# A change to a kernel

A Trainium2 kernel in raw Bass. Each change is traced through the code before it is run; then its result is given, and at the end why.

## The inputs

From the reference program:

~~~python
D_MODEL = 1024
BATCH = 1
SEQ = 256
DEPTH = 1
CHUNK = 64
D_MIX = D_MODEL
CONV_WIDTH = D_MIX // 2
CONV_GROUPS = 8
CONV_K = 3
HGRN_WIDTH = D_MIX - CONV_WIDTH
HGRN_HEADS = 4
HGRN_DK = HGRN_WIDTH // HGRN_HEADS
HGRN_DV = HGRN_WIDTH // HGRN_HEADS
N_PROJ_SLOTS = 7
PROJ_WIDTH = 3 * CONV_WIDTH + 4 * HGRN_WIDTH
MEM_LEN = 256
XATTN_HEADS = 4
XATTN_HEAD_DIM = D_MODEL // XATTN_HEADS
N_GROUPS = 4
EXPERTS_PER_GROUP = 4
N_EXPERTS = N_GROUPS * EXPERTS_PER_GROUP
TOPK_IN_GROUP = 2
D_EXPERT = D_MODEL // 2
EPS = 1e-6
D_RNN = 1344
LRU_BLOCKS = 4
LRU_BLOCK_W = D_RNN // LRU_BLOCKS
CONV_W = 4
LRU_C = 8.0
N_HEADS = 16
HEAD_DIM = 64
N_KV_GROUPS = 4
HEADS_PER_GROUP = N_HEADS // N_KV_GROUPS
CMP_BLOCK = 32
CMP_STRIDE = 16
SEL_BLOCK = 64
N_SELECT = 16
WINDOW = 512
PHI_HIDDEN = 256
Q_BLOCK = 32
SEL_FORCED = 1e4
NEG_INF = -1e30
REL_BUCKETS = 32
REL_MAX_DIST = 128
D_FF = 4 * D_MODEL
NORM_EPS = 1e-6
Q_W = N_HEADS * HEAD_DIM
KV_W = N_KV_GROUPS * HEAD_DIM
def setup_inputs(seed=0):
    out = dict(first_inputs(seed))
    for name, value in second_inputs(seed + 1).items():
        if name != "x":
            out[name + "_2"] = value
    return out
def setup_inputs(seed=0):
    import zlib
    import numpy as np
    out = dict(_drawn_inputs(seed))
    spreads = {}
    factors = {'hgrn_norm': 3.069,
     'xattn_norm': 8.0,
     'mem_norm': 8.0,
     'b_group': 59.445,
     'b_expert': 24.98,
     'gate_a_b_2': 8.0,
     'gate_x_b_2': 5.295,
     'phi_k_pe_2': 8.0,
     'phi_v_pe_2': 3.624,
     'q_norm_2': 8.0,
     'kc_norm_2': 8.0,
     'ks_norm_2': 8.0,
     'kw_norm_2': 8.0,
     'ffn_norm': 5.204}
    for name, (base, spread) in spreads.items():
        noise = np.random.default_rng([zlib.crc32(name.encode()), seed]).standard_normal(out[name].shape)
        drawn = base * np.exp(spread * noise) if base else spread * noise
        out[name] = __import__('jax').numpy.asarray(drawn.astype(out[name].dtype))
    for name, factor in factors.items():
        out[name] = (out[name] * factor).astype(out[name].dtype)
    return out
~~~

## The kernel

This version passes the check below. Parts that the changes do not touch are left out, as marked.

~~~python
from contextlib import ExitStack
import numpy as np
import concourse.bass as bass
from concourse import mybir
F32 = mybir.dt.float32
F32R = mybir.dt.float32r
ALU = mybir.AluOpType
ACT = mybir.ActivationFunctionType
AX = mybir.AxisListType
EPS = 1e-6
SLOT = 2048
RING = 4
# ... lines 13 to 17 left out
STEPS = 14
# ... lines 19 to 38 left out
SOURCE = {key: (place, expert, u) for name in ("gate", "up", "down") for x in range(STEPS) for key, place, expert, u in units_of(name, x)}
MIX_OUT = (2, 3, 0, 1)
def unit_plan():
    p = []
    def add(name, js, parts=128, n=2048):
        for j in js:
            p.append(((name, j), parts, n))
    for t in ("hf", "hq", "hi", "k", "v", "hg", "cc", "cx", "cb"):
        add(t, range(4 if t in ("k", "v") else 2))
# ... lines 48 to 50 left out
    for x in range(STEPS + 1):
        for name in ("gate", "up"):
            if x < STEPS:
                add(name, [key[1] for key, _, _, _ in units_of(name, x)])
        if x > 0:
# ... lines 56 to 64 stand in the diff
    add("out2", range(4))
    add("min", range(2))
    for j in range(1, 8):
# ... lines 68 to 74 left out
CST = [("ident", 128), ("ones", 128), ("nh", 16), ("rev", 128), ("sel", 143), ("scan", 256), ("bdiag", 128),
# ... lines 76 to 85 left out
def spans(table):
    out, at = {}, 0
# ... lines 88 to 91 left out
class Two:
    def __init__(self, f, r):
        self.f, self.r = f, r
    def re(self, how, **k):
        return Two(self.f.rearrange(how, **k), self.r.rearrange(how, **k))
# ... lines 97 to 103 left out
        self.n += 1
        return self.n
SEMS = """l_x0 l_x1 l_c l_cb l_s l_sb l_m l_f l_b l_t l_i l_o l_g w0 w1 w2 w3 w4 w5 w6 w7 w8 w_hi w_lo w_lo0 w_used pe_done c_dve c_act c_pool
# ... lines 107 to 120 stand in the diff
FILL_KV = [("k", j, c) for j in range(4) for c in range(2)] + [("v", 2 * j + u, i) for j in range(2) for u in range(2) for i in range(2)]
FILL_MIX = [(t, j, c) for t in ("hg", "cc", "cx", "cb") for j in range(2) for c in range(2)]
def build(nc, x, mem, cst, sml, bcon, fng, moe, weights, table, out):
    plan = unit_plan()
    at = {key: n for n, (key, _, _) in enumerate(plan)}
    offset_of, end = {}, 0
    for key, parts, w in stored():
        offset_of[key] = end
        end += parts * w
# ... lines 130 to 136 stand in the diff
    last = {}
    for n in range(len(plan)):
        allowed = range(RING + 5) if n in extra else range(RING)
        slot = min(allowed, key=lambda a: (last.get(a, -1), a))
        slots.append(slot)
        before.append(last.get(slot))
# ... lines 143 to 145 left out
    with ExitStack() as ctx:
# ... lines 147 to 151 left out
        def at_word(a, n, parts=128):
            names[0] += 1
            t = [nc.alloc_sbuf_tensor_at(f"{c}{names[0]}", [128, n], d, offset=base + 4 * a) for c, d in (("f", F32), ("r", F32R))]
            return Two(t[0][0:parts, :], t[1][0:parts, :])
# ... lines 156 to 168 left out
        XT = place(2048).re("p (c t) -> p c t", c=8)
        XH = place(2048).re("p (c t) -> p c t", c=8)
# ... lines 171 to 173 left out
        area0 = top[0]
        banks = [ctx.enter_context(nc.psum_tensor(f"bank{i}", [128, 512], F32)) for i in range(8)]
# ... lines 176 to 179 left out
        ident = C("ident")
# ... lines 181 to 258 left out
        ge, oh, pick, o1, o2 = (ex4[:, n] for n in range(5))
# ... lines 260 to 262 left out
        ogi = nc.alloc_sbuf_tensor_at("ogi", [128, 4], mybir.dt.int32, offset=base + 4 * (area0 + area_at[0]))
        room(4)
        HG, HD = ([room(512) for _ in range(2)] for _ in range(2))
        HT_, HTH = ([room2(512).re("p (c s) -> p c s", c=4) for _ in range(2)] for _ in range(2))
        YE, YEH = (room2(1024).re("p (h f) -> p h f", h=2) for _ in range(2))
        area_at[0] = 0
# ... lines 269 to 275 stand in the diff
        later_at = area_at[0]
        XR, XRH = (room2(2048).re("p (c t) -> p c t", c=8) for _ in range(2))
        sqv = XR.f.rearrange("p c t -> p (c t)")
# ... lines 279 to 285 left out
        QK = room(3072)
        QKv = QK.rearrange("p (i h d) -> p i h d", i=2, h=24)
        VS = room(1024).rearrange("p (i s f) -> p i s f", i=2, s=2)
# ... lines 289 to 295 stand in the diff
        PC = PCC[:, 0:1024].rearrange("p (i h c) -> p i h c", i=2, h=16)
# ... lines 297 to 303 stand in the diff
        KDv = KDD.rearrange("p (i s g u d) -> p i s g u d", i=2, s=2, g=4, u=2)
        pe_ = S("pe").rearrange("p (b i) -> p b i", b=2)
        w2 = S("w2").rearrange("p (b f d) -> p b f d", b=2, f=2)
# ... lines 307 to 311 left out
        YB = XNP.re("p (c t) -> p c t", c=8)
        Pb = [QK[:, 768 * a:768 * a + 768] for a in range(4)]
        PTb = [KCN.rearrange("p g u d -> p (g u d)")[:, 0:768], BLP.f[:, 0:768], BLP.f[:, 768:1536], HRP[:, 0:768]]
# ... lines 315 to 327 left out
        rows = [[[small(1) for _ in range(6)] for _ in range(2)] for _ in range(6)]
# ... lines 329 to 336 left out
        SUMS = [0, 4, 8, 12, 16, 24]
        SCALES = [0, 2, 4, 6, 8, 12]
        ORDER = (0, 2, 1, 3)
# ... lines 340 to 347 left out
        bank_at, full = {}, {}
        def high_of(n):
            _, parts, w = plan[n]
            k = number[n] % HIGH
            return highs[0:parts, k * SLOT:k * SLOT + w]
        def slot_of(n):
            _, parts, w = plan[n]
            if slots[n] >= RING:
                return spare[slots[n] - RING][0:parts, 0:w]
            return ring[0:parts, slots[n] * SLOT:slots[n] * SLOT + w]
        def landed(n):
            return s[f"w{slots[n]}"], 16 * (1 + slots[:n].count(slots[n]))
# ... lines 360 to 373 left out
        def _(e):
# ... lines 375 to 377 left out
            begun, ended = set(), set()
# ... lines 379 to 381 left out
            def take(key):
                order = [b for b in rotation[0]]
                while order[rotation[1] % len(order)] in begun:
                    rotation[1] += 1
                b = order[rotation[1] % len(order)]
                rotation[1] += 1
                bank_at[key] = b
                if b in freed:
                    e.wait_ge(s[freed[b][0]], freed[b][1])
                return b
            def mm3(o, lh, ll, rh, rl, start, stop):
                e.matmul(o, lh.r, rh.r, start=start, stop=False)
                e.matmul(o, lh.r, rl.r, start=False, stop=False)
                return e.matmul(o, ll.r, rh.r, start=False, stop=stop)
# ... lines 396 to 439 left out
            def proj_turned(name, q, src, evac):
# ... lines 441 to 448 left out
                wh, wl = high_of(n).re("p (k f) -> p k f", k=8), slot_of(n).re("p (k f) -> p k f", k=8)
# ... lines 450 to 461 left out
            def proj_t(name, j, c, nk, M, src, evac):
                key = (name, j)
                n = at[key]
                let_go()
                if c == 0:
                    b = take(key)
                    begun.add(b)
                    e.wait_ge(s["w_lo"], number[n] + 1)
                b = bank_at[key]
                wh, wl = high_of(n).re("p (k f) -> p k f", k=nk), slot_of(n).re("p (k f) -> p k f", k=nk)
                o = banks[b][0:M, c * 256:c * 256 + 256]
                for k in range(nk):
                    m = mm3(o, wh[:, k, c * M:(c + 1) * M], wl[:, k, c * M:(c + 1) * M], src[1][:, k, :], src[0][:, k, :],
                            k == 0, k == nk - 1)
                if c == 1:
                    m.then_inc(s["w_used"], 1)
                    ended.add(b)
                    freed[b] = (evac, READ_AT[key] if evac in ("ev_a", "ev_d") else j + 1)
            def proj_r(name, j0, u, i, src):
# ... lines 481 to 488 left out
                wh, wl = high_of(n).re("p (k f) -> p k f", k=4), slot_of(n).re("p (k f) -> p k f", k=4)
# ... lines 490 to 525 left out
            def add_back(call, keys, lhs, q=None):
                bs = [take(("add", call, a)) for a in range(4)]
                nk = 2 * len(keys)
                for ui, key in enumerate(keys):
                    n = at[key]
                    e.wait_ge(s["w_lo"], number[n] + 1)
                    wh, wl = high_of(n).re("p (k f) -> p k f", k=2), slot_of(n).re("p (k f) -> p k f", k=2)
# ... lines 533 to 551 left out
            XTT = (XT, XH)
# ... lines 553 to 778 left out
            def tile_in(name, x):
# ... lines 780 to 782 left out
                if x not in PAIRED:
                    for key, _, _, u in units_of(name, x):
# ... lines 785 to 789 left out
                        wh, wl = high_of(n).re("p (k f) -> p k f", k=4), slot_of(n).re("p (k f) -> p k f", k=4)
                        for b, (y, t) in zip(bs, parts):
                            for kk in range(4):
                                if key == ("gate", 0) and y == 0 and kk == 2:
                                    e.wait_ge(s["w_lo"], number[n] + 1)
                                if name == "gate" and y == 0:
                                    e.wait_ge(s["xg_l"], 4 * u + kk + 1)
# ... lines 797 to 800 left out
                        m.then_inc(s["w_used"], 1)
                else:
                    e.wait_ge(s["xg_f"], 2)
                    units = units_of(name, x)
                    for u in range(2):
                        ns = [at[key] for key, _, _, half in units if half == u]
                        for n in ns:
                            e.wait_ge(*landed(n))
                        ws = [slot_of(n).f.rearrange("p (k f) -> p k f", k=4) for n in ns]
                        for kk in range(4):
                            k = 4 * u + kk
                            for a in range(2):
                                m = e.matmul(banks[bs[0]][64 * a:64 * a + 64, :], XG4[:, k, :], ws[a][:, kk, :], start=k == 0, stop=k == 7,
                                             skip_group_check=True)
                                if kk == 3:
                                    m.then_inc(s["w_used"], 1)
                ended.update(bs)
                let_go()
            def turn_hidden(x):
                for y, _ in parts_of(x):
                    b = take(("th", y))
                    e.wait_ge(s["ev_d"], READ_AT["hid", y])
# ... lines 823 to 826 left out
            def tile_out(x, between=None):
                parts, units = parts_of(x), units_of("down", x)
                for y, t in parts:
# ... lines 830 to 832 left out
                    if x not in PAIRED:
                        e.wait_ge(s["ht_l"], hidden_lows(y))
                    else:
                        e.wait_ge(s["ht_h"], y + 1)
                for u in range(2):
                    if x not in PAIRED:
                        n = at[units[u][0]]
                        e.wait_ge(s["w_lo"], number[n] + 1)
                        wh, wl = high_of(n).re("p (k f) -> p k f", k=2), slot_of(n).re("p (k f) -> p k f", k=2)
# ... lines 842 to 851 left out
                        m.then_inc(s["w_used"], 1)
                    else:
                        (y, t), = parts
                        ns = [at[key] for key, _, _, half in units if half == u]
                        for n in ns:
                            e.wait_ge(*landed(n))
                        ws = [slot_of(n).f.rearrange("p (k f) -> p k f", k=2) for n in ns]
                        for a in range(2):
                            f = slice(a * 512, (a + 1) * 512)
                            for kk in range(2):
                                k = 2 * u + kk
                                for half in range(2):
# ... lines 864 to 866 left out
                                    if a == 1 and kk == 1:
                                        m.then_inc(s["w_used"], 1)
# ... lines 869 to 881 left out
            def scatter(t):
                ended.update(bank_at["dn", t, a] for a in range(2))
                let_go()
                for h in range(2):
                    for i in range(2):
                        a = 2 * i + h
                        b = take(("add", 2 + t, a))
                        e.wait_ge(s["pt"], t + 1)
                        e.wait_ge(s["y_l"], 2 * t + h + 1)
# ... lines 891 to 901 left out
            e.wait_ge(s["cmb"], 1)
# ... lines 903 to 924 left out
            for c in range(2):
                proj_t("kcvc", 1, c, 8, 128, XRR, "ev_d")
            for name in ("ksvs", "kwvw", "q2a", "q2b"):
                if name == "kwvw":
# ... lines 929 to 931 left out
                    freed[b] = ("bi_t", 1)
                if name == "q2a":
                    wait_turn(5)
                for u in range(2):
                    for i in range(2):
                        proj_r(name, 0, u, i, XTT if name in ("q2a", "q2b") else XRR)
# ... lines 938 to 972 stand in the diff
            e.wait_ge(s["gn_c"], 1)
            for i in range(2):
                m = e.transpose(banks[b][:, i * 48:(i + 1) * 48], GNT[0:48, i * 128:(i + 1) * 128], ident[0:48, 0:48])
            full["gnt"] = done(m)
            freed[b] = ("gn", 1)
            b = take("kc")
            e.wait_ge(s["ht"], 1)
            for p in range(2):
                for g in range(4):
                    for f in range(2):
                        m = e.matmul(banks[b][0:15, p * 256 + g * 64:p * 256 + (g + 1) * 64], HT[:, p, f, g * 15:(g + 1) * 15], w2[:, p, f, :],
                                     start=f == 0, stop=f == 1)
            full["kc"] = done(m)
            freed[b] = ("kc_v", 1)
            for c in range(4):
                b = take(("qt", c))
                e.wait_ge(s["qn"], 2)
                for j in range(2):
                    for i in range(2):
                        m = e.transpose(banks[b][:, (2 * j + i) * 128:(2 * j + i + 1) * 128],
                                        QKv[:, i, 4 * c + 2 * j:4 * c + 2 * j + 2, :].rearrange("p h d -> p (h d)"), ident)
# ... lines 994 to 1109 left out
            def lru(bk):
                n = at["lru", bk]
                let_go()
                e.wait_ge(s["w_lo"], number[n] + 1)
                e.wait_ge(s["xc"], bk + 1)
                wh, wl = (v.re("p (x k f) -> p x k f", x=2, k=3) for v in (high_of(n), slot_of(n)))
# ... lines 1116 to 1130 left out
            def proj_a(jc):
# ... lines 1132 to 1136 left out
                wh, wl = high_of(n).re("p (k f) -> p k f", k=12), slot_of(n).re("p (k f) -> p k f", k=12)
# ... lines 1138 to 1169 left out
            def mlp_out(j):
                e.wait_ge(s["z"], 2 * j + 2)
                for u in range(2):
                    n = at["mout", 2 * j + u]
                    e.wait_ge(s["w_lo"], number[n] + 1)
                    wh, wl = high_of(n).re("p (k f) -> p k f", k=2), slot_of(n).re("p (k f) -> p k f", k=2)
# ... lines 1176 to 1193 left out
        def _(e):
            own = Chain(s["c_act"])
            reads = [0]
            def read_out(key, instruction):
                reads[0] += 1
                assert READ_AT[key] == reads[0], key
                instruction.then_inc(s["ev_a"], 1)
            def high(n):
                if n < len(plan) and split[n]:
                    e.wait_ge(*landed(n))
                    if number[n] >= HIGH:
                        e.wait_ge(s["w_used"], split_unit[number[n] - HIGH] + 1)
                    e.activation(high_of(n).r, slot_of(n).f, ACT.Copy).then_inc(s["w_hi"], 1)
            def ahead(key):
                high(at[key] + 2)
            def square(r, src, a, n=0):
                i, hf = a // 2, a % 2
                number = SUMS[r] + (ORDER.index(a) + 4 * n if r == 4 else ORDER.index(a) if r in (2, 3, 5) else a)
# ... lines 1212 to 1231 left out
            def wait_unit(key):
                e.wait_ge(s["w_used"], at[key] + 1)
# ... lines 1234 to 1329 left out
            def high_of_half(i):
                e.wait_ge(s["yb0"], i + 1)
                e.activation(ORH[half(i)].r, OR[half(i)].f, ACT.Copy).then_inc(s["yb_h"], 1)
# ... lines 1333 to 1335 left out
            e.activation(KDT, banks[bank_at["kdt"]][:, :], ACT.Copy).then_inc(s["kdt"], 1)
# ... lines 1337 to 1355 left out
            def weights_of(h):
                e.wait_ge(s["xs_mx"], h + 1)
# ... lines 1358 to 1361 left out
                m.then_inc(s["xs_e"], 1)
            def turned_shares(h):
                e.wait_ge(s["pe_done"], full["xt", h])
                e.activation(PT[:, :, h, :], banks[bank_at["xt", h]][:, :].rearrange("p (m t) -> p m t", m=2), ACT.Copy).then_inc(s["xt_a"], 1)
# ... lines 1366 to 1376 left out
            for h in range(4):
                e.wait_ge(s["pe_done"], full["xo", h])
                e.activation(OT[pair(h)].f, banks[bank_at["xo", h]][:, :].rearrange("p (c t) -> p c t", c=2), ACT.Copy).then_inc(s["xo_c"], 1)
                e.wait_ge(s["xo_c"], h + 1)
                e.activation(OTH[pair(h)].r, OT[pair(h)].f, ACT.Copy).then_inc(s["xo_h"], 1)
            for j in range(2):
                ahead(("o", j))
            def rows_high(a):
                f = (slice(None), a // 2, slice(512 * (a % 2), 512 * (a % 2) + 512))
                e.activation(XMH.r[f], X[f], ACT.Copy).then_inc(s["xn_h"], 1)
# ... lines 1387 to 1393 left out
            e.activation(XT[tile_cut(1, 0)].f, banks[bank_at["turn", 3, 1]][:, :].rearrange("p (j t) -> p j t", j=4), ACT.Copy).then_inc(s["n_ea"], 1)
# ... lines 1395 to 1401 left out
            def gathered(c):
                e.wait_ge(s["pe_done"], full["xg", c])
                e.activation(XGH.r[:, c, :], banks[bank_at["xg", c]][:, :], ACT.Copy, scale=S("g_ffn")[:, c:c + 1]).then_inc(s["xg_h"], 1)
            def hidden_high(x):
                for y, _ in parts_of(x):
# ... lines 1407 to 1410 left out
                    e.activation(dst, banks[bank_at["th", y]][:, :].rearrange("p (c s) -> p c s", c=4), ACT.Copy).then_inc(s["ht_h"], 1)
            def outcome_high(t):
                if t:
                    e.wait_ge(s["pe_done"], full["add", 1 + t, 3])
                for h in range(2):
# ... lines 1416 to 1419 left out
                    e.activation(YEH.r[:, h, :], banks[bank_at["dn", t, h]][:, :], ACT.Copy).then_inc(s["y_h"], 1)
            def gates(x):
                for y, t in parts_of(x):
# ... lines 1423 to 1426 left out
                    e.wait_ge(s["pt"], t + 1)
                    if y >= 2:
                        e.wait_ge(s["ev_d"], READ_AT["hid", y - 2])
                    read_out(("silu", y), e.activation(HG[y % 2], banks[bank_at["gate", y]][:, :], ACT.Silu, scale=CW[t][:, 4:5]))
            def first_gate_high(part):
                n, f = at["gate", 0], slice(1024 * part, 1024 * part + 1024)
                if part == 0:
                    e.wait_ge(s["w_used"], split_unit[number[n] - HIGH] + 1)
                    e.wait_ge(s["g_w"], 16)
                else:
                    e.wait_ge(*landed(n))
                e.activation(high_of(n)[:, f].r, slot_of(n)[:, f].f, ACT.Copy).then_inc(s["w_hi0" if part == 0 else "w_hi"], 1)
# ... lines 1439 to 1465 left out
            high_and_square(4, 4, OUT2 - 1)
            ahead(("kcvc", 0))
            for a in ORDER:
# ... lines 1469 to 1477 stand in the diff
            ahead(("ksvs", 1))
            for name in ("ksvs", "kwvw", "q2a", "q2b"):
# ... lines 1480 to 1493 stand in the diff
                    else:
                        wait_unit((name, 1))
                    o = banks[bank_at[name, 0, i]][:, :]
                    if name in ("ksvs", "kwvw"):
                        w = int(name == "kwvw")
                        e.wait_ge(s["ev_d"], READ_AT["kcvc", 0])
                        e.activation(QKv[:, i, 16 + 4 * w:20 + 4 * w, :], o[:, 0:256].rearrange("p (g d) -> p g d", g=4), ACT.Copy, scale=rcol[:, i:i + 1])
                        m = e.activation(VS[:, i, w, :], o[:, 256:512], ACT.Copy, scale=rcol[:, i:i + 1])
                    else:
# ... lines 1503 to 1509 stand in the diff
            for i in range(2):
# ... lines 1511 to 1531 stand in the diff
            b = bank_at["kc"]
            for h in range(4):
                e.activation(VC[32 * h:32 * h + 15, :, :], banks[b][0:15, 256:512].rearrange("p (g d) -> p g d", g=4), ACT.Copy)
            e.activation(KCN[0:15, :, 0, :], banks[b][0:15, 0:256].rearrange("p (g d) -> p g d", g=4), ACT.Copy).then_inc(s["kc_v"], 1)
            ahead(("ug", 3))
            gelu_out(3)
            for sg in range(4):
                e.wait_ge(s["pe_done"], full["kt", sg])
                e.activation(KT[:, sg // 2, 2 * (sg % 2):2 * (sg % 2) + 2, :], banks[bank_at["kt", sg]][:, :].rearrange("p (j t) -> p j t", j=2),
                             ACT.Copy, scale=S("kn")[:, sg // 2:sg // 2 + 1]).then_inc(s["kt"], 1)
            ahead(("ug", 4))
# ... lines 1543 to 1547 left out
            for gh in range(2):
                e.wait_ge(s["pe_done"], full["pct", gh])
                e.activation(PCT[:, 2 * gh:2 * gh + 2, :], banks[bank_at["pct", gh]][:, :].rearrange("p (j t) -> p j t", j=2), ACT.Copy).then_inc(s["pct"], 1)
            def turned_p(g):
# ... lines 1552 to 1554 left out
                e.activation(PTb[g % 4][:, 0:256], banks[bank_at["at0", g // 2]][:, 256 * (g % 2):256 * (g % 2) + 256], ACT.Copy).then_inc(s["at_ta"], 1)
                e.wait_ge(s["pe_done"], full["at1", g])
                e.activation(PTb[g % 4][:, 256:768], banks[bank_at["at1", g]][:, :], ACT.Copy).then_inc(s["at_ta"], 1)
# ... lines 1558 to 1571 left out
            def conv_high(bk):
# ... lines 1573 to 1577 left out
                e.activation(XCH[bk % 2].r, XC[of_block(bk)], ACT.Copy).then_inc(s["xc_h"], 1)
            def yb_high(j):
                e.wait_ge(s["at_y"], 2 * j + 2)
                e.activation(YBH[pair(j)].r, YB[pair(j)].f, ACT.Copy).then_inc(s["yb2_h"], 1)
            for p in range(10):
# ... lines 1583 to 1594 left out
                if p >= 2:
                    e.wait_ge(s["pe_done"], full["ao", 2 * p - 3])
                    e.activation(YB.f[:, p - 2, :], banks[bank_at["ao", p - 2]][:, 256:512], ACT.Copy).then_inc(s["at_y"], 1)
# ... lines 1598 to 1607 left out
            def lru_gates(bk):
                R, I, _, _ = lv[bk % 2]
# ... lines 1610 to 1620 left out
            def lru_tanh(bk):
                R, _, T, _ = lv[bk % 2]
# ... lines 1623 to 1635 left out
            def lru_root(bk):
                M = lv[bk % 2][3]
                e.wait_ge(s["lr_m"], bk + 1)
                e.activation(M, M, ACT.Sqrt, scale=-1.0).then_inc(s["lr_sq"], 1)
            def lru_high(bk):
# ... lines 1641 to 1643 left out
                e.activation(GEH[of_block(bk)].r, GE[of_block(bk)].f, ACT.Copy).then_inc(s["gy_h"], 1)
# ... lines 1645 to 1721 left out
        def _(e):
# ... lines 1723 to 1726 left out
            def read_out(key, instruction):
                reads[0] += 1
                assert READ_AT[key] == reads[0], key
                instruction.then_inc(s["ev_d"], 1)
            def low(n):
                if n < len(plan) and split[n]:
                    e.wait_ge(s["w_hi"], number[n] + 1)
                    e.tensor_tensor(slot_of(n).r, slot_of(n).f, high_of(n).r.bitcast(F32), ALU.subtract).then_inc(s["w_lo"], 1)
            def ahead(key):
                low(at[key] + 2)
            def wait_unit(key):
                e.wait_ge(s["w_used"], at[key] + 1)
            def low_of(value, value_high):
                return e.tensor_tensor(value.r, value.f, value_high.r.bitcast(F32), ALU.subtract)
# ... lines 1741 to 1756 left out
                e.tensor_tensor(dst[pair(p)].f, dst[pair(p)].f, banks[bank_at["row", q]][:, 0:256].unsqueeze(1).to_broadcast([128, 2, 256]),
                                ALU.mult).then_inc(s["n_mu"], 1)
# ... lines 1759 to 2045 left out
                e.scalar_tensor_tensor(out=xmx[:, a], in0=xmx[:, a], scalar=-1.0, in1=xsc, op0=ALU.mult, op1=ALU.mult).then_inc(s["xs_mx"], 1)
# ... lines 2047 to 2123 left out
                e.tensor_tensor(O5[:, :, 0:4], o1, o2, ALU.add).then_inc(s["cmb"], 1)
# ... lines 2125 to 2142 left out
                e.tensor_copy(ogi[:, :], order).then_inc(s["og"], 1)
# ... lines 2144 to 2160 left out
            def turned(t):
                b = bank_at["pt", t]
                e.wait_ge(s["pe_done"], full["pt", t])
# ... lines 2164 to 2170 left out
                e.tensor_copy(CW[t], banks[b][:, 256:261]).then_inc(s["pt"], 1)
            def hidden(x):
                for y, t in parts_of(x):
# ... lines 2174 to 2177 left out
                    e.wait_ge(s["ev_a"], READ_AT["silu", y])
                    e.wait_ge(s["pt"], t + 1)
# ... lines 2180 to 2185 left out
            def hidden_low(x):
                for y, _ in () if x in PAIRED else parts_of(x):
                    e.wait_ge(s["ht_h"], y + 1)
                    e.tensor_tensor(HT_[y % 2].r, banks[bank_at["th", y]][:, :].rearrange("p (c s) -> p c s", c=4), HTH[y % 2].r.bitcast(F32),
                                    ALU.subtract).then_inc(s["ht_l"], 1)
            def outcome_low(g):
                for h in range(2):
                    e.wait_ge(s["y_h"], 2 * g + h + 1)
                    e.tensor_tensor(YE.r[:, h, :], banks[bank_at["dn", g, h]][:, :], YEH.r[:, h, :].bitcast(F32), ALU.subtract).then_inc(s["y_l"], 1)
# ... lines 2195 to 2199 left out
                    e.tensor_tensor(xs, banks[bank_at["add", 2 + g, a]][:, :], xs, ALU.add).then_inc(s["x_add"], 1)
            def rows_low(n, a):
                f = (slice(None), a // 2, slice(512 * (a % 2), 512 * (a % 2) + 512))
                e.wait_ge(s["xn_h"], n + 1)
                e.tensor_tensor(XM.r[f], X[f], XMH.r[f].bitcast(F32), ALU.subtract).then_inc(s["xn_l"], 1)
            def strips_out(i):
                e.wait_ge(s["pe_done"], full["rl", i])
                e.tensor_copy(LT[:, i * 128:(i + 1) * 128], banks[bank_at["rl", i]][:, 0:128]).then_inc(s["n_er"], 1)
# ... lines 2208 to 2289 left out
            def scaled_unit(p):
                wait_unit(("kcvc", p))
                o = KDD[:, 512 * p:512 * p + 512].rearrange("p (j t) -> p j t", j=2)
                read_out(("kcvc", p), e.tensor_tensor(o, banks[bank_at["kcvc", p]][:, :].rearrange("p (j t) -> p j t", j=2),
                                                      SCR.unsqueeze(1).to_broadcast([128, 2, 256]), ALU.mult))
            def blocks(p):
                e.wait_ge(s["ev_d"], READ_AT["kcvc", p])
                o = KDD[:, 512 * p:512 * p + 512].rearrange("p (j t) -> p j t", j=2)
                for g in range(4):
                    for par in range(2):
                        lo, hi = 64 * (g % 2), 64 * par
                        src, dst = o[lo:lo + 64, g // 2, :], BL[p].f[hi:hi + 64, :, g, :]
                        for half in range(2):
# ... lines 2303 to 2312 stand in the diff
            ahead(("kcvc", 1))
            e.wait_ge(s["pe_done"], full["row", 4])
            e.tensor_copy(rcol, banks[bank_at["row", 4]][:, 256:258])
            after(own(e.tensor_copy(SCR, banks[bank_at["row", 4]][:, 0:256])))
# ... lines 2317 to 2323 left out
            e.tensor_tensor(PCC[0:16, 1024:1536], banks[bank_at["bi"]][0:16, :], PCC[0:16, 512:1024], ALU.add).then_inc(s["bi_t"], 1)
            ahead(("kwvw", 0))
            blocks(0)
            for name in ("kwvw", "q2a", "q2b"):
                if name != "kwvw":
                    ahead((name, 0))
# ... lines 2330 to 2363 stand in the diff
            e.memset(U2s[1][:, :, 0:3], 0.0).then_inc(s["pad"], 1)
            kr, kq = KCN[0:15, :, 0, :], KCN[0:15, :, 3, :]
            e.wait_ge(s["kc_v"], 1)
            after(own(e.tensor_tensor(kq, kr, kr, ALU.mult)))
# ... lines 2368 to 2372 left out
            for c in range(4):
                e.wait_ge(s["pe_done"], full["qt", c])
                e.tensor_scalar(QT[:, 2 * c:2 * c + 2, :], banks[bank_at["qt", c]][:, :].rearrange("p (j t) -> p j t", j=2), S("qn"), 0.125,
                                ALU.mult, ALU.mult).then_inc(s["qt"], 1)
            ahead(("ug", 3))
# ... lines 2378 to 2381 left out
            e.wait_ge(s["bc_z"], 1)
# ... lines 2383 to 2395 left out
            e.wait_ge(s["gn"], 1)
# ... lines 2397 to 2410 left out
            def convolve(j):
                e.wait_ge(s["ev_a"], READ_AT["ur", j])
# ... lines 2413 to 2423 left out
            def yb_low(j):
                e.wait_ge(s["yb2_h"], j + 1)
                low_of(YB[pair(j)], YBH[pair(j)]).then_inc(s["yb2"], 1)
# ... lines 2427 to 2451 left out
            def lru_square(bk):
                R, _, T, M = lv[bk % 2]
# ... lines 2454 to 2456 left out
            def lru_scan(bk):
                R, I, T, _ = lv[bk % 2]
# ... lines 2459 to 2462 left out
            def lru_low(bk):
                e.wait_ge(s["gy_h"], bk + 1)
                low_of(GE[of_block(bk)], GEH[of_block(bk)]).then_inc(s["gy"], 1)
            def gated_b(j):
                wait_unit(("pb", j))
                e.wait_ge(s["ev_a"], READ_AT["gb", j])
# ... lines 2469 to 2511 left out
                e.scalar_tensor_tensor(out=gate_a(j).f, in0=gate_a(j).f, scalar=1.0, in1=banks[bank_at["pa", j]][:, :].rearrange("p (c t) -> p c t", c=2),
                                       op0=ALU.add, op1=ALU.mult).then_inc(s["ga_o"], 1)
# ... lines 2514 to 2547 left out
        def _(e):
# ... lines 2549 to 2611 left out
            def lru_scaled(bk, k):
                _, I, _, M = lv[bk % 2]
# ... lines 2614 to 2634 left out
        def _(e):
# ... lines 2636 to 2638 left out
            for n, (key, parts, w) in enumerate(plan):
# ... lines 2640 to 2644 left out
                if before[n] is not None:
                    e.wait_ge(s["w_used"], before[n] + 1)
                name, j = key
                if key in SOURCE:
                    place_, expert, u = SOURCE[key]
                    if key == ("gate", 0):
                        e.wait_ge(s["og"], 1)
# ... lines 2652 to 2659 left out
                if key == ("gate", 0):
                    e.dma_start(slot_of(n)[:, 0:w // 2].f, src[:, 0:w // 2]).then_inc(s["g_w"], 16)
                    e.dma_start(slot_of(n)[:, w // 2:w].f, src[:, w // 2:w]).then_inc(s[f"w{slots[n]}"], 16)
                else:
                    e.dma_start(slot_of(n).f, src).then_inc(s[f"w{slots[n]}"], 16)
def constants():
    at, n = spans(CST)
# ... lines 2667 to 2690 left out
def kernel(**inputs):
# ... lines 2692 to 2695 left out
    I = {k: _np.asarray(v) for k, v in inputs.items()}
    f32 = _np.float32
    def rows(w, n0, n1, k0=0, k1=None, parts=128):
        w = w[k0:k1, n0:n1]
        return w.reshape(-1, parts, w.shape[1]).transpose(1, 0, 2)
# ... lines 2701 to 2703 left out
    at = 0
# ... lines 2705 to 2710 left out
    def unit(key):
# ... lines 2712 to 2725 left out
        if name in ("gate", "up"):
            return rows(I["w_" + name][0][j // 2], 0, 512, (j % 2) * 512, (j % 2) * 512 + 512)
        if name == "down":
            return rows(I["w_down"][0][j // 2], 0, 1024, (j % 2) * 256, (j % 2) * 256 + 256)
        if name == "kcvc":
            return halves(w_in2, cuts["kc"], j)
        if name in ("ksvs", "kwvw", "q2a", "q2b"):
            c = {"ksvs": cuts["ks"], "kwvw": cuts["kw"], "q2a": cuts["q"], "q2b": cuts["q"] + 512}[name]
            return rows(w_in2, c, c + 512, j * 512, j * 512 + 512)
        if name in ("ur", "ug"):
            return halves(w_in2, cuts[name], j, 224)
        if name in ("ga", "gb"):
            return halves(w_in2, cuts[name], j)
# ... lines 2739 to 2745 stand in the diff
            return halves(I["proj_b_2"][0], 0, j)
        return halves(I["w_mlp_in_2"][0], 0, j)
    weights = _np.concatenate([_np.ascontiguousarray(unit(key)).reshape(-1) for key, _, _ in stored()])
# ... lines 2749 to 2755 left out
    for name, key in (("g_mix", "mix_norm"), ("g_xa", "xattn_norm"), ("g_mem", "mem_norm"), ("g_ffn", "ffn_norm"),
                      ("g_mix2", "norm_mix_2"), ("g_mlp", "norm_mlp_2")):
# ... lines 2758 to 2774 left out
    put("qn", _np.tile(I["q_norm_2"][0], 2)[:, None])
# ... lines 2776 to 2797 left out
~~~

## The check

Each version is built for the chip and then run in the instruction-level simulator with its race detector on. The run must end, and the outputs must be finite and agree with the reference within bounds. A version can fail by a data race, a semaphore race, a deadlock, NaN or inf, wrong values, a read of memory that it has not written, or a refusal by the build. The simulator fills memory that was never written with NaN and refuses most reads of bytes that still belong to an earlier tile.

## Change 1, to the kernel above

~~~diff
--- before.py
+++ after.py
@@ -56,9 +56,10 @@
             add("down", [key[1] for key, _, _, _ in units_of("down", x - 1)])
     for t in ("kcvc", "ksvs", "kwvw", "q2a", "q2b"):
         add(t, range(2))
-    add("ug", range(2), n=1792)
-    add("w1", range(4))
-    add("ug", range(2, 6), n=1792)
+    add("w1", range(2))
+    add("ug", range(1), n=1792)
+    add("w1", range(2, 4))
+    add("ug", range(1, 6), n=1792)
     for name, j in ATT_FILL + RNN:
         parts, n = {"ur": (128, 1792), "lru": (112, 2016), "pa": (112, 1536)}.get(name, (128, 2048))
         add(name, [j], parts, n)
@@ -107,14 +108,14 @@
 n_sq n_rs n_dg n_ev n_mu n_hi n_lo sw_hi sw sv_d sv_a sp ev_a ev_d x_add xf x4
 hg_f hg_k hg_ln hg_b hg_eb hg_kd0 hg_kd1 hg_kd kdt hs_d hs_e hs_k hs_q hs_w hs_sm
 ya_h ya hs_s os_q os_v os_r os_s os_o yb0 yb_h yb
-xs_mx xs_e xs_p xt_a xt_d xo_c xo_h xo n_er n_ea g_w r_bi cmb oh pa og xn_h xn_l xg_h xg_l xg_f pt ht_h ht_l y_h y_l bi_t bc_z bl_f bl_h bl gn_c gn hr_q hr_r qn
+xs_mx xs_e xs_p xt_a xt_d xo_c xo_h xo n_er n_ea g_w r_bi cmb oh pa og xn_h xn_l xg_h xg_l xg_f pt ht_h ht_l y_h y_l bi_t bc_z bl gn_c gn hr_q hr_r qn
 ht kc_v kc_m kc_p qt kt kct cs_ev cs_m cs_e pc_z pc pct
 at_ev at_mx at_e at_rv at_sc at_ta at_y yb2_h yb2 xc_h xc cv lr_g lr_a lr_m lr_sq lr_u lr_s lr_gy lr_g3 gy_h gy
 warm w_hi0 gb_o ga_o mg mg_h mg2d z_r z z_h fin pad""".split()
 ACT_READS = ([("hf", 0), ("hf", 1), ("hq", 0), ("hq", 1), ("hi", 0), ("hi", 1)] + [("k", j) for j in range(4)]
              + [("v", j) for j in range(4)] + [("hg", 0), ("hg", 1), ("cc", 0), ("cc", 1)] + [("q", j) for j in range(4)]
              + [("silu", y) for y in range(PARTS)] + [(t, i) for t in ("ksvs", "kwvw", "q2a", "q2b") for i in range(2)]
-             + [("ug", 0), ("ug", 1), ("w1", 0), ("w1", 1)] + [("ug", j) for j in range(2, 6)]
+             + [("ug", 0), ("w1", 0), ("ug", 1)] + [("ug", j) for j in range(2, 6)]
              + ATT_FILL + [("gb", j) for j in range(4)] + [("min", j) for j in range(16)])
 DVE_READS = ([("cx", 0), ("cx", 1), ("cb", 0), ("cb", 1)] + [("hid", y) for y in range(PARTS)] + [("kcvc", 0), ("kcvc", 1)])
 READ_AT = {key: n + 1 for keys in (ACT_READS, DVE_READS) for n, key in enumerate(keys)}
@@ -130,7 +131,7 @@
     split, number = [], []
     for key, _, _ in plan:
         number.append(sum(split))
-        split.append(not (key in SOURCE and 8 <= key[1] < 16))
+        split.append(not (key in SOURCE and 8 <= key[1] < 16) and key[0] != "w1")
     split_unit = [n for n in range(len(plan)) if split[n]]
     slots, before = [], []
     extra = range(at["gate", 0], at["down", 31] + 1)
@@ -269,7 +270,6 @@
         XC = room(3072, 112).rearrange("p (c t) -> p c t", c=12)
         KDD = at_word(area0 + 1024, 2048).f
         SCR = KDD[:, 1024:1280]
-        BLH = at_word(area0 + 3072, 1920)
         U2s = [room(518, 112).rearrange("p (c t) -> p c t", c=2) for _ in range(2)]
         GA01 = room2(1024).re("p (c t) -> p c t", c=4)
         GE = room2(3072, 112).re("p (c t) -> p c t", c=12)
@@ -289,7 +289,6 @@
         VC = room(256).rearrange("p (g d) -> p g d", g=4)
         BLP = room2(1920)
         BL = [BLP[:, 960 * p:960 * p + 960].re("p (i g c) -> p i g c", i=16, g=4) for p in range(2)]
-        BLHs = [BLH[:, 960 * p:960 * p + 960].re("p (i g c) -> p i g c", i=16, g=4) for p in range(2)]
         GA23 = at_word(area0 + area_at[0], 1024).re("p (c t) -> p c t", c=4)
         GB = at_word(area0 + area_at[0] + 1024, 2048).f.rearrange("p (c t) -> p c t", c=8)
         PCC = room(2048)
@@ -297,7 +296,7 @@
         PCT = PCC[:, 1024:2048].rearrange("p (g t) -> p g t", g=4)
         GN = room(96).rearrange("p (i h x) -> p i h x", i=2, h=16)
         HRP = room(768)
-        HR, GNT = HRP[:, 0:512].rearrange("p (b f) -> p b f", b=2), HRP[:, 512:768]
+        HR, GNT = HRP[:, 0:256], HRP[:, 512:768]
         HT = room(240).rearrange("p (b f n) -> p b f n", b=2, f=2)
         KCT = room(60).rearrange("p (g c) -> p g c", g=4)
         KCN = room(1024).rearrange("p (g u d) -> p g u d", g=4, u=4)
@@ -938,35 +937,41 @@
                     if name == "ksvs" and u == 0:
                         scale_row(4)
                         scale_row(5)
+            hidden_kv = take(("w1", 0))
+            begun.add(hidden_kv)
+            def half_kv(u):
+                if u == 0:
+                    e.wait_ge(s["bl"], 2)
+                for p in range(2):
+                    e.wait_ge(*landed(at["w1", 2 * u + p]))
+                ws = [slot_of(at["w1", 2 * u + p]).f.rearrange("p (i f) -> p i f", i=8) for p in range(2)]
+                for ii in range(8):
+                    i = 8 * u + ii
+                    for p in range(2):
+                        m = e.matmul(banks[hidden_kv][64 * p:64 * p + 60, 0:256], BL[p].f[:, i, :, :].rearrange("p g c -> p (g c)"), ws[p][:, ii, :],
+                                     start=i == 0, stop=i == 15, skip_group_check=True)
+                        if ii == 7:
+                            m.then_inc(s["w_used"], 1)
+            half_kv(0)
             b = take("gn")
             for k in range(8):
                 m = mm3(banks[b][0:48, 0:256], WNH[:, 48 * k:48 * k + 48], WN[:, 48 * k:48 * k + 48], XH[:, k, :], XT[:, k, :], k == 0, k == 7)
             full["gn"] = done(m)
             freed[b] = ("gn_c", 1)
-            for j in range(2):
+            for c in range(2):
+                proj_t("ug", 0, c, 8, 112, XTT, "ev_a")
+            half_kv(1)
+            ended.add(hidden_kv)
+            freed[hidden_kv] = ("ev_a", READ_AT["w1", 0])
+            for j in (1, 2):
                 for c in range(2):
                     proj_t("ug", j, c, 8, 112, XTT, "ev_a")
+            b = take("ht")
+            e.wait_ge(s["ev_a"], READ_AT["w1", 0])
             for p in range(2):
-                b = take(("w1", p))
-                if p == 0:
-                    e.wait_ge(s["bl"], 2)
-                for u in range(2):
-                    n = at["w1", 2 * p + u]
-                    e.wait_ge(s["w_lo"], number[n] + 1)
-                    wh, wl = high_of(n).re("p (i f) -> p i f", i=8), slot_of(n).re("p (i f) -> p i f", i=8)
-                    for ii in range(8):
-                        i = 8 * u + ii
-                        m = mm3(banks[b][0:60, 0:256], BLHs[p][:, i, :, :].re("p g c -> p (g c)"), BL[p][:, i, :, :].re("p g c -> p (g c)"),
-                                wh[:, ii, :], wl[:, ii, :], i == 0, i == 15)
-                    m.then_inc(s["w_used"], 1)
-                freed[b] = ("ev_a", READ_AT["w1", p])
-            for c in range(2):
-                proj_t("ug", 2, c, 8, 112, XTT, "ev_a")
-            b = take("ht")
-            e.wait_ge(s["ev_a"], READ_AT["w1", 1])
-            for p in range(2):
+                d = slice(64 * p, 64 * p + 60)
                 for f in range(2):
-                    m = e.transpose(banks[b][:, (2 * p + f) * 60:(2 * p + f + 1) * 60], HR[0:60, p, f * 128:(f + 1) * 128], ident[0:60, 0:60])
+                    m = e.transpose(banks[b][:, (2 * p + f) * 60:(2 * p + f + 1) * 60], HR[d, f * 128:(f + 1) * 128], ident[d, d])
             full["ht"] = done(m)
             freed[b] = ("ht", 1)
             b = take("gnt")
@@ -1469,9 +1474,6 @@
                 e.wait_ge(s["xf"], ORDER.index(a) + 1)
                 square(4, XF, a, 1)
             e.dma_start(PCC[0:32, 0:1024], bcon).then_inc(s["l_b"], 16)
-            def block_high(p):
-                e.wait_ge(s["bl_f"], p + 1)
-                e.activation(BLH[:, 960 * p:960 * p + 960].r, BLP[:, 960 * p:960 * p + 960].f, ACT.Copy).then_inc(s["bl_h"], 1)
             ahead(("kcvc", 1))
             ahead(("ksvs", 0))
             turn_high(5)
@@ -1480,14 +1482,14 @@
                 if name != "ksvs":
                     ahead((name, 0))
                     ahead((name, 1))
-                if name in ("q2a", "q2b"):
-                    block_high(int(name == "q2b"))
                 if name == "kwvw":
                     e.wait_ge(s["bi_t"], 1)
                     e.dma_start(table.ap(), PCC[0:16, 1024:1536]).then_inc(s["l_t"], 16)
                 if name == "q2a":
                     e.wait_ge(s["l_t"], 16)
                     e.dma_start(BI1, bass.AP(table, 128, [[1, 128], [512, 16], [1, 256]])).then_inc(s["l_i"], 16)
+                if name == "q2b":
+                    high(at["ug", 0])
                 for i in range(2):
                     if i == 0:
                         e.wait_ge(s["pe_done"], full[name, 0])
@@ -1503,7 +1505,6 @@
                         j = int(name == "q2b")
                         m = e.activation(QKv[:, i, 8 * j:8 * j + 8, :], o.rearrange("p (g d) -> p g d", g=8), ACT.Copy)
                     read_out((name, i), m)
-            ahead(("ug", 0))
             e.wait_ge(s["pe_done"], full["gn"])
             e.activation(GNT[0:48, :], banks[bank_at["gn"]][0:48, 0:256], ACT.Copy).then_inc(s["gn_c"], 1)
             e.wait_ge(s["ev_a"], READ_AT["q2b", 1])
@@ -1511,21 +1512,23 @@
                 if i == 1:
                     e.wait_ge(s["hr_r"], 1)
                 e.activation(sqv[:, 0:1536], QK[:, i * 1536:(i + 1) * 1536], ACT.Square).then_inc(s["hr_q"], 1)
-            ahead(("ug", 1))
             e.wait_ge(s["hr_r"], 3)
             e.activation(hr, hr, ACT.Sqrt).then_inc(s["hr_q"], 1)
+            high(at["ug", 1])
             def gelu_out(j):
                 wait_unit(("ug", j))
                 read_out(("ug", j), e.activation(GE.f[pair(j)], banks[bank_at["ug", j]][0:112, :].rearrange("p (j t) -> p j t", j=2), ACT.Gelu_apprx_tanh))
             gelu_out(0)
+            wait_unit(("w1", 3))
+            for p in range(2):
+                d = slice(64 * p, 64 * p + 60)
+                m = e.activation(HR[d, :], banks[bank_at["w1", 0]][d, 0:256], ACT.Gelu_apprx_tanh)
+            read_out(("w1", 0), m)
+            high(at["ug", 2])
             gelu_out(1)
-            for p in range(2):
-                ahead(("w1", 2 * p))
-                ahead(("w1", 2 * p + 1))
-                wait_unit(("w1", 2 * p + 1))
-                read_out(("w1", p), e.activation(HR[0:60, p, :], banks[bank_at["w1", p]][0:60, 0:256], ACT.Gelu_apprx_tanh))
-            ahead(("ug", 2))
+            high(at["ug", 3])
             gelu_out(2)
+            high(at["ug", 4])
             e.wait_ge(s["pe_done"], full["gnt"])
             e.activation(GN.rearrange("p i h x -> p (i h x)"), banks[bank_at["gnt"]][:, 0:96], ACT.Sigmoid).then_inc(s["gn"], 1)
             e.wait_ge(s["pe_done"], full["kc"])
@@ -2303,10 +2306,7 @@
                             w = src[:, 16 * half:16 * half + 240].rearrange("p (c i) -> p i c", i=16)
                             i8 = slice(8 * half, 8 * half + 8)
                             m = e.tensor_tensor(dst[:, i8, :], w[:, 1 - par:16:2, :], pe_[hi:hi + 64, p, i8].unsqueeze(2).to_broadcast([64, 8, 15]), ALU.add)
-                m.then_inc(s["bl_f"], 1)
-            def block_low(p):
-                e.wait_ge(s["bl_h"], p + 1)
-                low_of(BLP[:, 960 * p:960 * p + 960], BLH[:, 960 * p:960 * p + 960]).then_inc(s["bl"], 1)
+                m.then_inc(s["bl"], 1)
             for q in (4, 5):
                 for i in range(2):
                     diagonal(q, i)
@@ -2330,34 +2330,31 @@
                 ahead((name, 1))
                 if name == "q2a":
                     blocks(1)
-                    block_low(1)
                 if name == "kwvw":
                     e.wait_ge(s["n_rs"], SCALES[4] + 4)
                     for a in range(4):
                         cols = (slice(None), a // 2, slice((a % 2) * 512, (a % 2 + 1) * 512))
                         e.wait_ge(s["xf"], ORDER.index(a) + 1)
                         e.tensor_scalar(X[cols], XF[cols], rows[4][a // 2][4], None, ALU.mult).then_inc(s["x4"], 1)
-                    block_low(0)
-            ahead(("ug", 0))
+            low(at["ug", 0])
             for i in range(2):
                 e.wait_ge(s["hr_q"], i + 1)
                 e.tensor_reduce(hs[:, 24 * i:24 * i + 24], sqv[:, 0:1536].rearrange("p (h d) -> p h d", h=24), AX.X, ALU.add).then_inc(s["hr_r"], 1)
             e.wait_ge(s["hr_r"], 2)
             after(own(e.tensor_scalar(hs, hs, 1.0 / 64, EPS, ALU.mult, ALU.add)))
             e.reciprocal(hr, hs).then_inc(s["hr_r"], 1)
-            ahead(("ug", 1))
             e.wait_ge(s["hr_q"], 3)
             for i in range(2):
                 if i == 1:
-                    ahead(("w1", 0))
+                    low(at["ug", 1])
                 e.tensor_tensor(QKv[:, i, 0:16, :], QKv[:, i, 0:16, :], hr[:, 24 * i:24 * i + 16].unsqueeze(2).to_broadcast([128, 16, 64]), ALU.mult)
                 for u in range(2):
                     m = e.tensor_tensor(KDv[:, i, :, :, u, :].rearrange("p s g d -> p (s g) d"), QKv[:, i, 16:24, :],
                                         hr[:, 24 * i + 16:24 * i + 24].unsqueeze(2).to_broadcast([128, 8, 64]), ALU.mult)
                 m.then_inc(s["qn"], 1)
-            for u in range(1, 4):
-                ahead(("w1", u))
-            ahead(("ug", 2))
+            low(at["ug", 2])
+            low(at["ug", 3])
+            low(at["ug", 4])
             e.wait_ge(s["pe_done"], full["ht"])
             e.tensor_copy(HT.rearrange("p b f n -> p (b f n)"), banks[bank_at["ht"]][:, 0:240]).then_inc(s["ht"], 1)
             e.memset(U2s[0][:, :, 0:3], 0.0)
@@ -2739,7 +2736,7 @@
         if name == "lru":
             return _np.stack([rows(I["gate_a_w_2"][0][j], 0, 336, parts=112), rows(I["gate_x_w_2"][0][j], 0, 336, parts=112)], axis=1)
         if name == "w1":
-            return rows(I["phi_v_w1_2" if j // 2 else "phi_k_w1_2"][0], 0, 256)[:, ::-1][:, 8 * (j % 2):8 * (j % 2) + 8]
+            return rows(I["phi_v_w1_2" if j % 2 else "phi_k_w1_2"][0], 0, 256)[:, ::-1][:, 8 * (j // 2):8 * (j // 2) + 8]
         if name == "pa":
             return halves(I["proj_a_2"][0], 0, j, 128, 112)
         if name == "pb":
~~~

### Trace

1. The hunks in diff order.
- Plan: after `q2b` come w1 0,1, ug 0, w1 2,3, ug 1 to 5.
- Semaphores: `bl_f` and `bl_h` leave. `ACT_READS` becomes ug0, w1 0, ug1, ug2 to ug5.
- `split` becomes false for `w1`.
- `BLH` and `BLHs` leave; `HR` becomes `HRP[:, 0:256]`, with the two branches on partitions 0:60 and 64:124.
- PE: `half_kv` computes both branches in plain fp32 in one bank, `hidden_kv`, around gn and ug0. The `ht` transposes read slice `d`.
- ACT: `block_high` leaves, the highs of ug0 to ug4 are explicit, and one w1 read-out is made by two activations.
- DVE: `block_low` leaves, `blocks` increments `bl`, and the lows of ug0 to ug4 are explicit.
- Host: the w1 numbering becomes branch `j % 2`, half `j // 2`.

2. Does every split unit get exactly one `high` and one `low`, in plan order? On ACT, `ahead(("q2b", 0))` and `ahead(("q2b", 1))` now reach w1 0 and w1 1, where `split[n]` is false, so they do nothing. Then `high(at["ug", 0])` runs, followed by ug1, ug2, ug3 and ug4. The kept `ahead(("ug", 3))` reaches ug5, and `ahead(("ug", 4))` reaches the unit after it. On DVE the sequence is low ug0, ug1, ug2, ug3, ug4, then the kept `ahead(("ug", 3))`. No unit is doubled or skipped, so `number[n] + 1` matches both `w_hi` and `w_lo`.

3. Does `w_used` still rise in plan order? `half_kv(0)` increments at `ii == 7` for p=0 and p=1, giving w1 0 and w1 1. `proj_t` for ug0 increments once at c=1. `half_kv(1)` gives w1 2 and w1 3, and then ug1 and ug2 follow. That equals the plan. Matmuls complete in program order by the Trainium skill's TensorE page, so each count covers all earlier reads of its unit.

4. Is the raw weight present when PE reads it? `e.wait_ge(*landed(at["w1", 2 * u + p]))` waits for the full 16 of that slot, for both units. The slot's next transfer waits on `w_used` at that unit, so the slot semaphore cannot rise past the waited value beforehand. With four slots in rotation, w1 2 follows q2b1, w1 3 follows w1 0, ug1 follows w1 1, ug2 follows ug0, ug3 follows w1 2, ug4 follows w1 3 and ug5 follows ug1.

5. Is there a cycle?
- ACT's `high` of ug0 stands before the q2b read-outs. It needs q2b0 used and an earlier high buffer released. PE can finish q2b without those read-outs, since its highs came in the q2a trip.
- PE then passes `bl` at 2, because DVE runs `blocks(0)` before its loop and `blocks(1)` in the q2a trip.
- ACT reads `gn`, squares, signals `hr_q` 3, and makes ug1 high, which needs w1 1 used by `half_kv(0)`.
- `gelu_out(0)` needs ug0, whose low DVE makes ahead of its reductions. The w1 read needs w1 3, which PE reaches right after ug0.
- `high` of ug2 follows and needs ug0 used. `gelu_out(1)` needs ug1, whose low stands in the second DVE trip. High of ug3 needs w1 2 used, and `gelu_out(2)` needs ug2. High of ug4 needs w1 3 used.
- DVE then reaches `full["ht"]`, which PE reaches after ug2 once the w1 read is done. The `kc` group waits on that copy, and ACT waits for `kc` afterwards. No edge points backwards.

6. Can the long-lived bank be handed out in the middle? `begun.add(hidden_kv)` follows the take, and `take` skips members of `begun`. `ended.add` comes after `half_kv(1)`, and `freed` names `READ_AT["w1", 0]`, which ACT reaches before the ug1 read-out. The body of `let_go` is left out. Its printed use in `proj_t` has the same add-then-end form.

7. Do two accumulation groups in one bank clear each other? The p=0 output is partitions 0:60, quadrants 0 and 1; p=1 is 64:124, quadrants 2 and 3. The skill's PSUM page gives the zero region as the bank times the quadrants written, so the two `start` matmuls clear disjoint bits. The last matmul of each has i=15. ug0 runs in between, in another bank.

8. Shapes and operands: `BL[p].f[:, i, :, :]` flattens to 128 × 60, and `ws[p][:, ii, :]` is 128 × 256 from a 2048-wide slot. The output is 60 × 256 fp32, 1024 bytes of a 2048-byte bank. Output start 64 is a legal column tile. Both operands are the fp32 views, never rounded, and `BLP.f` is what `blocks` writes: all 16 i, all g, and both 64-partition halves.

9. Do the read-outs line up? ug0, w1, ug1, ug2 is the order of the ACT code and of the list. The w1 read increments only on the second activation, but ACT is strict FIFO by the skill, and that increment belongs to the later instruction. `HR[d, :]` is written on 0:60 and 64:124; the transposes read exactly those rows. `ident[d, d]` for 64:124 is a diagonal block, hence an identity.

10. The `ht` transposes use rows 0:60 and then rows 64:124, and write columns 0:120 and 120:240 of one bank, on the same 128 partitions. Could that be a PSUM conflict? The PSUM page warns that TensorE writes from different row tiles into one bank and quadrant can raise a collision. Here p=0's second transpose and p=1's first are adjacent with no wait. The columns are disjoint and all are issued by one engine. Whether a K=60 fp32 transpose runs as a 64-row tile overlapping its neighbour is not settled by the printed lines. This stays as a residual risk.

11. What waits left with the removed blocks? `block_high` ordered ACT behind `bl_f`, only for its own read of `BLP`. `block_low` rewrote `BLP`, which now keeps full values until PE finishes. The first later writer shown is `PTb` in the attention, after ACT has consumed w1. `BLH` was an overlay by `at_word`, so no allocation moves with it. The overlay of `BI1` is left out.

12. Host packing: unit w1 2u+p holds branch p and reversed rows 8u to 8u+7, matching `i = 8 * u + ii`. HT's b index is p, as `(2 * p + f) * 60` keeps. Values should agree, with fp32 in place of the split product.

13. Counts, semaphores, bank ownership and values close. The riskiest new access is the `ht` transposes from row starts 0 and 64 into one bank; their disjoint columns and single queue speak for safety, with the row-tile rule left open. The forecast is a pass, with a bank conflict as the main alternative.

Verdict before the run: it passes the check (chance of passing: 71 in 100).

### Result

The version failed with a data race.

~~~text
PsumBankConflict: PSUM bank conflict (core 0): PE WRITE(bank6) and the earlier PE WRITE(bank6) both use PSUM bank 6, partitions 0-31, and nothing orders them: the earlier instruction is PE instruction #3479 and engine PE is only synchronized with PE instructions through #3381. PSUM collision: two Tensor Engine matmuls from different row tiles (stationary operands at SBUF partitions 0 and 64, tiling mode 64x128) write the same PSUM bank quadrant (partitions 0-127 and 0-127) without ordering. The PE array runs different row tiles of one tiling mode concurrently; on trn2 this is NRT error 1004 (PSUM_COLLISION) at 4 or more fp32 columns per matmul and silently wrong sums at 1-2 columns.
Prior Instruction I-4326 :  PE Matmult out=[dt.float32@bank6_set+60:[[512, 128], [1, 60]]] in=[dt.float32@f3_53_set:[[937, 60], [1, 60]], dt.float32@f103_254_set+128:[[768, 60], [1, 128]]] start_tensor_calc=True stop_tensor_calc=True is_transpose=True tile_size=(64, 128) tile_position=(0, 0) 
Current Instruction I-4327 :  PE Matmult out=[dt.float32@bank6_set+120:[[512, 128], [1, 60]]] in=[dt.float32@f3_53_set+60032:[[937, 60], [1, 60]], dt.float32@f103_254_set+49152:[[768, 60], [1, 128]]] start_tensor_calc=True stop_tensor_calc=True is_transpose=True tile_size=(64, 128) tile_position=(64, 0) 
~~~

## Trying a fix

Step 10 names this fault: I-4326 and I-4327 are the `ht` transposes at rows 0 and 64, both writing bank6, synchronized only through #3381. A repair must complete p=0 before p=1 starts. A PE wait supplies that order without another bank, while keeping both branches together.

~~~diff
--- before.py
+++ after.py
@@ -973,4 +973,6 @@
                 for f in range(2):
                     m = e.transpose(banks[b][:, (2 * p + f) * 60:(2 * p + f + 1) * 60], HR[d, f * 128:(f + 1) * 128], ident[d, d])
+                if p == 0:
+                    e.wait_ge(s["pe_done"], done(m))
             full["ht"] = done(m)
             freed[b] = ("ht", 1)
~~~

The wait holds row tile 64 until the last row-tile-0 transpose has completed, and with it the earlier one. It adds one `pe_done` increment; `done` likely returns the running count, as every stored `full` value suggests, so later waits shift with it. It waits only on earlier PE work and cannot close a cycle. `half_kv` uses column tiles with full K, and `gnt` has its own bank. The remaining risk is a later fault that this conflict hid. Chance of passing: 86 in 100.

The patched version passed the check.

The run confirms that the wait after p=0 removes the conflict and that no other fault stops the check; the patched version was not run on a chip. The wait cures the fault and gives up only the overlap of the two row tiles. "A repair must complete p=0 before p=1 starts" is too strong: separate banks would also do, as the rule concerns one bank. That `done` returns the count was a guess at left-out lines.

## Why change 1 failed

The deciding rule stands in the message and in the Trainium skill's PSUM page: different row tiles must not access one bank at the same time, and software must order them. Before the change, `HR[0:60, p, ...]` kept every `ht` transpose in the row tile at partition 0. A chip would be harmed: the page reports error 1004 at 4 or more fp32 columns, and each write has 60.

The trace in hindsight. Step 10 found the exact pair and the rule, then left it open with "is not settled by the printed lines". Step 13 let "their disjoint columns and single queue speak for safety" outweigh it. Neither protects. The PSUM page guards by bank and quadrant rather than by address, and asks software to order row tiles, although PE is one queue.

The tile question could also be settled. The TensorE page ties the row position to the operands' start partition, at 0, 32, 64 or 96. `HR[d, ...]` and `ident[d, d]` start at 0 and at 64 and have 60 rows each, so the two transposes occupy different row tiles. The patched version puts a wait on `pe_done` between the two trips of `p`, which the changed code lacked.

Step 7 rightly cleared `half_kv`: there the outputs differ in column tile and quadrant, and all 128 rows feed both.

To carry over. When a change moves a matmul's or transpose's SBUF operands to a different start partition, such as 64 beside 0, or puts the outputs of such instructions into one bank, check whether TensorE instructions in different row tiles of one tiling mode now write the same bank and quadrant with no wait for completion or explicit drain between them. Disjoint columns and queue order do not separate two such writes of one tiling mode.
